# A change to a kernel

A Trainium2 kernel in raw Bass. Each change is traced through the code before it is run; then its result is given, and at the end why.

## The inputs

From the reference program:

~~~python
D_MODEL = 1024
BATCH = 1
SEQ = 1024
DEPTH = 1
CHUNK = 64
HEAD_DIM = 64
N_HEADS_A = 8
N_KV_A = 2
GROUP_A = N_HEADS_A // N_KV_A
N_HEADS_B = 8
WIDTH_A = N_HEADS_A * HEAD_DIM
KV_WIDTH_A = N_KV_A * HEAD_DIM
WIDTH_B = N_HEADS_B * HEAD_DIM
MIX_WIDTH = WIDTH_A + WIDTH_B
WINDOW = 128
WIN_CHUNKS = WINDOW // CHUNK
BAND = WIN_CHUNKS * CHUNK
NUM_BUCKETS = 32
MAX_DISTANCE = 128
Q_BLOCK = 128
EPS = 1e-6
NEG_INF = -1e30
IN_SIZES = (WIDTH_A, KV_WIDTH_A, KV_WIDTH_A, WIDTH_A, WIDTH_B, WIDTH_B, WIDTH_B, WIDTH_B, N_HEADS_B)
IN_WIDTH = sum(IN_SIZES)
SPLITS = tuple(int(v) for v in np.cumsum(IN_SIZES)[:-1])
kernel_name = "hymba_swa_sinks_fox_gated_hybrid"
_drawn_inputs = setup_inputs
def setup_inputs(seed: int = 0) -> dict:
    key = jax.random.key(seed)
    ks = jax.random.split(key, 12)
    f32 = jnp.float32
    x = jax.random.normal(ks[0], (BATCH, SEQ, D_MODEL), f32)
    norm_gain = 1.0 + 0.05 * jax.random.normal(ks[1], (DEPTH, D_MODEL), f32)
    w_in = jax.random.normal(ks[2], (DEPTH, D_MODEL, IN_WIDTH), f32) * D_MODEL ** -0.5
    b_forget = 1.0 + 0.1 * jax.random.normal(ks[3], (DEPTH, N_HEADS_B), f32)
    q_norm_a = 1.0 + 0.05 * jax.random.normal(ks[4], (DEPTH, HEAD_DIM), f32)
    k_norm_a = 1.0 + 0.05 * jax.random.normal(ks[5], (DEPTH, HEAD_DIM), f32)
    q_norm_b = 1.0 + 0.05 * jax.random.normal(ks[6], (DEPTH, HEAD_DIM), f32)
    k_norm_b = 1.0 + 0.05 * jax.random.normal(ks[7], (DEPTH, HEAD_DIM), f32)
    sinks = 0.5 * jax.random.normal(ks[8], (DEPTH, N_HEADS_A), f32)
    rel_bias_table = 0.5 * jax.random.normal(ks[9], (NUM_BUCKETS, N_HEADS_A), f32)
    w_out = jax.random.normal(ks[10], (DEPTH, MIX_WIDTH, D_MODEL), f32) * MIX_WIDTH ** -0.5
    return {"x": x, "norm_gain": norm_gain, "w_in": w_in, "b_forget": b_forget,
            "q_norm_a": q_norm_a, "k_norm_a": k_norm_a, "q_norm_b": q_norm_b, "k_norm_b": k_norm_b,
            "sinks": sinks, "rel_bias_table": rel_bias_table, "w_out": w_out}
def setup_inputs(seed=0):
    import zlib
    import numpy as np
    out = dict(_drawn_inputs(seed))
    spreads = {}
    factors = {'b_forget': 4.281,
     'q_norm_a': 8.0,
     'k_norm_a': 8.0,
     'q_norm_b': 6.853,
     'k_norm_b': 7.403,
     'sinks': 8.0,
     'rel_bias_table': 2.797}
    for name, (base, spread) in spreads.items():
        noise = np.random.default_rng([zlib.crc32(name.encode()), seed]).standard_normal(out[name].shape)
        drawn = base * np.exp(spread * noise) if base else spread * noise
        out[name] = __import__('jax').numpy.asarray(drawn.astype(out[name].dtype))
    for name, factor in factors.items():
        out[name] = (out[name] * factor).astype(out[name].dtype)
    return out
~~~

## The kernel

This version passes the check below. Parts that the changes do not touch are left out, as marked.

~~~python
from contextlib import ExitStack
import numpy as np
import concourse.bass as bass
from concourse import mybir
F32 = mybir.dt.float32
F32R = mybir.dt.float32r
BF16 = mybir.dt.bfloat16
ALU = mybir.AluOpType
ACT = mybir.ActivationFunctionType
AX = mybir.AxisListType
P = 128
SEQ = 1024
DM = 1024
HD = 64
NH = 8
WID = NH * HD
NT = SEQ // P
NK = DM // P
NP = NH // 2
PAIR = 2 * HD
CHUNK = 64
KEYS_A = 192
BUCKETS = 32
TOEP = 320
EPS = 1e-6
BIG = 1e30
KV = 2 * 2 * HD
QA, KA, GA, QB, KB, VB, GB, FB = 0, 512, 768, 1280, 1792, 2304, 2816, 3328
CHUNKS = [QA, QB, KB, VB, GA, GB]
BANKS = 4
TILE_B = [7, 1, 5, 3, 6, 0, 4, 2]
LAG = 2
def hybrid_layer(nc, x, norm_gain, w_in, b_forget, q_norm_a, k_norm_a, q_norm_b, k_norm_b,
                 sinks, rel_table, w_out, one_hot, toep_dram, c_dram, out):
    with ExitStack() as ctx:
        at = [16512]
        def place(name, shape, dt, offset=None):
            size = int(np.prod(shape[1:])) * (2 if dt == BF16 else 4)
            o = at[0] if offset is None else offset
            if offset is None:
                at[0] += (size + 31) // 32 * 32
            return nc.alloc_sbuf_tensor_at(name, shape, dt, offset=o)
        def region(size):
            o = at[0]
            at[0] += size
            return o
        def sem(name):
            return ctx.enter_context(nc.semaphore(name))
# ... lines 49 to 52 left out
        r_vb = region(16384)
        r_ka = region(8192)
        r_vabias = region(4096 + 6176)
        r_work = region(12288)
# ... lines 57 to 64 left out
        v_a = place("v_a", [P, NT, PAIR], F32, r_vabias)
# ... lines 66 to 72 left out
        fe = place("fe", [NH, SEQ], F32, r_qk + 16384 + 4096)
        f_ones = place("f_ones", [NH, SEQ], F32, r_qk + 16384 + 8192)
        c_row = place("c_row", [NH, SEQ], F32, r_qk + 16384 + 12288)
        sq = place("sq", [P, 2, 512], F32, r_work)
        qn = place("qn", [P, 4, 512], F32, r_work + 4096)
        ge = place("ge", [P, 2, 512], F32, r_work)
        gate_b = place("gate_b", [P, NT, 1024], F32, r_hhi)
        stq_a = place("stq_a", [P, SEQ], F32, r_vb)
        stk_a = place("stk_a", [P, SEQ], F32, r_vb + 4096)
        prob_a = place("prob_a", [P, 4, 256], F32, r_vb + 8192)
        pT_a = place("pT_a", [P, 2, 256], F32, r_vb + 12288)
        stb_a = place("stb_a", [P, 2, KEYS_A + 1], F32, r_vb + 14336)
        hT_spare = place("hT_spare", [P, NT, 2, 512], F32, r_hhi)
        q_raw = hT_spare[:, 0:2, 1, :]
        q_hl0 = place("q_hl0", [P, 2, 512], F32R, r_raw)
        k_hi0 = place("k_hi0", [P, 2, 512], F32R, r_raw + 4096)
        k_lo0 = place("k_lo0", [P, 2, 512], F32R, r_vabias + 4096)
        k_raw0 = place("k_raw0", [P, 2, 512], F32, r_vabias + 4096)
        hT_spare_r = place("hT_spare_r", [P, NT, 2, 512], F32R, r_hhi)
        q_hl = [q_hl0[:, :, :], hT_spare_r[:, 2:4, 1, :]]
        k_hi = [k_hi0[:, :, :], hT_spare_r[:, 4:6, 1, :]]
        k_lo = [k_lo0[:, :, :], hT_spare_r[:, 6:8, 1, :]]
        k_raw = [k_raw0[:, :, :], hT_spare[:, 6:8, 1, :]]
# ... lines 96 to 115 left out
        def columns(n):
            cols[0] += n
            return small[:, cols[0] - n:cols[0]]
# ... lines 119 to 126 left out
        ps = nc.alloc_psum_tensor("ps", [P, 8, 512], F32)
        def prob_b(u):
            n = (TILE_B[u % 8] + 1) * P
            return (prob_big if u % 2 == 0 else prob_small)[:, (u // 2) % 2, 0:n]
        def scores_b(u):
            b = 0 if u % 2 == 0 else 2 + (u // 2) % 2
            return ps[:, b:b + 2 - u % 2, :].rearrange("p b s -> p (b s)")
        def slot_b(u):
            return 8 * ((u // 8) % 2) + TILE_B[u % 8]
        def is_last(p):
            return isinstance(p, int) and p == NP
        s_x = [sem(f"x_in{i}") for i in range(4)]
# ... lines 139 to 143 left out
        s_ck, s_wo = sem("c_keys_in"), sem("wo_in")
# ... lines 145 to 150 left out
        s_proj, s_evac = sem("projected"), sem("projection_read")
        s_sq, s_ss, s_rt, s_rs = sem("squared"), sem("squares_summed"), sem("root_set"), sem("rstd_set")
        s_T, s_Te = sem("qk_turned"), sem("qk_stored")
        s_gsc = sem("gains_scaled")
        s_f, s_fT, s_fa, s_fd = sem("f_tok_set"), sem("f_turned"), sem("f_act"), sem("f_dve")
        s_tb, s_tbe, s_fl, s_fle, s_bias = (sem("toep_row_made"), sem("toep_row_set"), sem("bias_flipped"),
                                            sem("bias_read"), sem("bias_masked"))
        s_ge, s_gd = sem("gate_exp"), sem("gate_chain")
        s_padz = sem("prob_pad_zero")
        s_st = [sem("head0_staged"), sem("head1_staged")]
        s_qkhi, s_qklo = sem("q_k_hi_set"), sem("q_k_lo_set")
        s_S, s_L, s_E = sem("scores_made"), sem("scores_biased"), sem("exponentials_set")
        s_PT0, s_PT1 = sem("probs_turned0"), sem("probs_turned1")
        s_pa, s_pd = sem("probs_T_by_act"), sem("probs_T_by_dve")
        s_O, s_y = sem("pv_made"), sem("y_written")
        s_ee, s_dt, s_rd = sem("sink_exp"), sem("denominator_set"), sem("denominator_inverted")
        s_yo, s_ga = sem("y_unscaled"), sem("y_a_gated")
        s_wohi, s_wolo = sem("wo_hi_set"), sem("wo_lo_set")
        s_yT, s_yhi, s_ylo = sem("y_turned"), sem("yT_hi_set"), sem("yT_lo_set")
        s_op, s_osb = sem("out_made"), sem("out_added")
        block = ctx.enter_context(nc.Block())
        def f32(ap):
            return ap.bitcast(F32)
        def chunk_cols(n):
            return CHUNKS[n - 1]
        @block.sync
        def _(sp):
            def load_x(t):
                if t >= 4:
                    sp.wait_ge(s_xT, 2 * (t - 4) + 2)
                sp.dma_start(xs[:, t % 4, :], x[t * P:(t + 1) * P, :]).then_inc(s_x[t % 4], 16)
            def load_w(n, half):
                if n >= 1:
                    sp.wait_ge(s_wlo, NK * (n - 1) + 4 * half + 4)
                c = chunk_cols(n)
                sp.dma_start(w_raw[:, 4 * half:4 * half + 4, :],
                             w_in[512 * half:512 * half + 512, c:c + 512].rearrange("(k p) c -> p k c", p=P)
                             ).then_inc(s_w[half], 16)
            load_x(0)
            sp.dma_start(gain_row[:, :], norm_gain.partition_broadcast(P)).then_inc(s_gain, 16)
            for half in range(2):
                rows = w_in[512 * half:512 * half + 512, :]
                sp.dma_start(w_raw[:, 4 * half:4 * half + 4, 0:KV],
                             rows[:, KA:KA + KV].rearrange("(k p) c -> p k c", p=P)).then_inc(s_w[half], 16)
                sp.dma_start(w_raw[:, 4 * half:4 * half + 4, KV:KV + NH],
                             rows[:, FB:FB + NH].rearrange("(k p) c -> p k c", p=P)).then_inc(s_w[half], 16)
            for t in range(1, NT):
                load_x(t)
# ... lines 199 to 207 left out
            def head_rows(r):
                return slice(r * HD, (r + 1) * HD)
            def stage_a(p, r):
                rows = head_rows(r)
                for dst, src in ((stq_a[rows, :], qkT[rows, 0, bass.ds(p, 1), :]),
                                 (stk_a[rows, :], kTa[rows, bass.ds(p // 2, 1), :]),
                                 (stb_a[:, r, :], bias_a[:, bass.ds(p * 2 + r, 1), :])):
                    sp.dma_start(dst, src.rearrange("p a s -> p (a s)")).then_inc(s_st[r], 16)
            def stage_b(p, r):
                for half in range(2):
                    for dst, which in ((k_raw[r], 2), (q_raw, 1)):
                        src = qkT[head_rows(r), which, bass.ds(p, 1), :].rearrange("p a (c s) -> p (a c) s", c=2)
                        sp.dma_start(dst[head_rows(half), :, :], src).then_inc(s_st[r], 16)
                sp.dma_start(c_keys[:, r:r + 1, :], c_dram[bass.ds(p * 2 + r, 1), :].partition_broadcast(P)
                             ).then_inc(s_st[r], 16)
            def load_wo(k):
                sp.dma_start(wo_raw[:, :], w_out[bass.ds(k * P, P), :]).then_inc(s_wo, 16)
            for n in range(2, 4):
                load_w(n, 0)
# ... lines 227 to 234 left out
            with sp.Fori(1, NP) as p:
                for r in range(2):
                    sp.wait_ge(s_L, p * 16 + (8 * r - 8))
                    stage_a(p, r)
            load_w(6, 0)
            load_w(6, 1)
            sp.wait_ge(s_cw, 16)
            sp.wait_ge(s_wlo, 7 * NK)
            sp.wait_ge(s_proj, 6 * NT + 2)
            stage_b(0, 0)
            load_wo(0)
            sp.wait_ge(s_proj, 7 * NT)
            sp.wait_ge(s_qklo, 2)
            stage_b(0, 1)
            with sp.Fori(1, NP) as p:
                sp.wait_ge(s_L, p * 16 + 56)
                stage_b(p, 0)
                sp.wait_ge(s_wolo, p * 2 - 1)
                load_wo(p * 2 - 1)
                sp.wait_ge(s_L, p * 16 + 64)
                stage_b(p, 1)
                sp.wait_ge(s_wolo, p * 2)
                load_wo(p * 2)
            sp.wait_ge(s_wolo, NK - 1)
            load_wo(NK - 1)
            for t in range(NT):
                if t == 0:
                    for r in range(2):
                        sp.wait_ge(s_st[r], (48 + 80) * NP)
                if t >= 2:
                    sp.wait_ge(s_osb, 2 * (t - 2) + 2)
# ... lines 266 to 269 left out
            sp.wait_ge(s_osb, 2 * NT)
            sp.dma_start(out[(NT - 1) * P:, :], o_sb[:, (NT - 1) % 2, :]).then_inc(s_o[(NT - 1) % 2], 16)
            sp.wait_ge(s_o[0], 16 * NT // 2)
            sp.wait_ge(s_o[1], 16 * NT // 2)
        @block.gpsimd
        def _(pool):
            nc.gpsimd.memset(ident[:, :], 0.0).then_inc(s_zero, 1)
            nc.gpsimd.memset(flip[:, :], 0.0).then_inc(s_zero, 1)
            nc.gpsimd.memset(mask_h[:, :], 0.0).then_inc(s_zero, 1)
            nc.gpsimd.memset(prob_a[:, :, 0:CHUNK], 0.0).then_inc(s_padz, 1)
            pool.wait_ge(s_zero, 3)
            nc.gpsimd.affine_select(out=ident[:, :], in_=ident[:, :], compare_op=ALU.not_equal, fill=1.0,
                                    base=0, pattern=[[-1, P]], channel_multiplier=1).then_inc(s_cst, 1)
            nc.gpsimd.affine_select(out=flip[:, :], in_=flip[:, :], compare_op=ALU.not_equal, fill=1.0,
                                    base=-(P - 1), pattern=[[1, P]], channel_multiplier=1).then_inc(s_cst, 1)
            nc.gpsimd.affine_select(out=mask_h[:, :], in_=mask_h[:, :], compare_op=ALU.is_ge, fill=BIG,
                                    base=0, pattern=[[-1, P]], channel_multiplier=1).then_inc(s_cst, 1)
            pool.wait_ge(s_cst, 3)
            nc.gpsimd.tensor_copy(ident_h[:, :], ident[:, :]).then_inc(s_cst, 1)
            parts = pool.alloc_register("wo_parts")
            pool.reg_mov(parts, 16)
            pool.wait_ge(s_proj, 7 * NT)
            with pool.Fori(0, NK) as k:
                hi, lo = (w[:, bass.ds(k, 1), :].rearrange("p a c -> p (a c)") for w in (wo_hi, wo_lo))
                pool.wait_ge(s_wo, parts)
                pool.reg_add(parts, parts, 16)
                nc.gpsimd.tensor_copy(hi, wo_raw[:, :]).then_inc(s_wohi, 1)
                pool.wait_ge(s_wohi, k + 1)
                nc.gpsimd.tensor_tensor(lo, wo_raw[:, :], f32(hi), ALU.subtract).then_inc(s_wolo, 1)
        @block.scalar
        def _(act):
            for dst, src in ((g_raw[:, 0:1], q_norm_a), (g_raw[:, 1:2], q_norm_b), (g_raw[:, 2:3], k_norm_b),
                             (g_raw[:, 3:4], k_norm_a)):
                for half in range(2):
                    act.dma_start(dst[half * HD:(half + 1) * HD, :], src.rearrange("a d -> d a")).then_inc(s_small, 16)
            act.dma_start(sink[:, :], sinks.partition_broadcast(P)).then_inc(s_small, 16)
            act.dma_start(bf[:, :], b_forget.partition_broadcast(P)).then_inc(s_small, 16)
            act.dma_start(table[:, :], rel_table).then_inc(s_hot, 16)
            act.dma_start(hot[:, :], one_hot).then_inc(s_hot, 16)
            def split_hi(n, cols, ks):
                for k in ks:
                    if isinstance(n, int) and n == 0:
                        act.wait_ge(s_w[k // 4], 32)
                    else:
                        act.wait_ge(s_w[k // 4], n * 16 + 32)
                        if k < NK - 1:
                            act.wait_ge(s_wused, n * (NK - 1) + (k - NK + 2))
                        else:
                            act.wait_ge(s_proj, n * NT)
                    nc.scalar.copy(w_hi[:, k, 0:cols], w_raw[:, k, 0:cols]).then_inc(s_whi, 1)
            def square_x(t):
                act.wait_ge(s_x[t % 4], 16 * (t // 4 + 1))
                nc.scalar.activation(x_sq[:, :], xs[:, t % 4, :], ACT.Square,
                                     accum_out=x_ss[:, t:t + 1]).then_inc(s_xsq, 1)
                act.wait_ge(s_xsq, t + 1)
                if t == 0:
                    act.wait_ge(s_gsc, 1)
                nc.scalar.activation(x_rt[:, t:t + 1], x_ss[:, t:t + 1], ACT.Sqrt, scale=1.0 / DM,
                                     bias=eps_t[:, 0:1]).then_inc(s_xrt, 1)
            def hT_high(t):
                for b in range(2):
                    act.wait_ge(s_xT, 2 * t + b + 1)
                    nc.scalar.copy(hT_hi[:, t, 4 * b:4 * b + 4, :],
                                   ps[:, 6 + b, :].rearrange("p (k c) -> p k c", k=4)).then_inc(s_hhi, 1)
            def norm_roots(j, t, groups):
                act.wait_ge(s_proj, j + 1)
                if not (isinstance(j, int) and j < 2):
                    act.wait_ge(s_ss, j - 1)
                nc.scalar.activation(sq[:, t % 2, 0:groups * HD], ps[:, t % BANKS, 0:groups * HD],
                                     ACT.Square).then_inc(s_sq, 1)
                act.wait_ge(s_ss, j + 1)
                nc.scalar.activation(rt[:, t % 2, 0:groups], ss[:, t % 2, 0:groups], ACT.Sqrt, scale=1.0 / HD,
                                     bias=eps_t[:, 0:1]).then_inc(s_rt, 1)
            def store_ka(j):
                act.wait_ge(s_T, j + 1)
                nc.scalar.activation(kTa[:, :, j * P:(j + 1) * P],
                                     ps[:, 4 + j % 2, 0:2 * P].rearrange("p (g c) -> p g c", g=2),
                                     ACT.Copy, scale=g_sc[:, 3:4]).then_inc(s_Te, 1)
            def store_qk(which, j, t):
                act.wait_ge(s_T, j + 1)
                nc.scalar.activation(qkT[:, bass.ds(which, 1), :, t * P:(t + 1) * P].rearrange("p a b c -> p (a b) c"),
                                     ps[:, 4 + t % 2, :].rearrange("p (g c) -> p g c", g=NP),
                                     ACT.Copy, scale=g_sc[:, bass.ds(which, 1)]).then_inc(s_Te, 1)
# ... lines 353 to 401 left out
            def exp_scores(p, u, base, pr, slot):
                act.wait_ge(s_L, p * 16 + (base + u + 1))
                nc.scalar.activation(pr, pr, ACT.Exp, scale=-1.0, bias=mx[:, slot:slot + 1],
                                     accum_out=den[:, slot:slot + 1]).then_inc(s_E, 1)
            def exp_sink(p, g):
                nc.scalar.activation(es[:, 4 * g:4 * g + 4], mx[:, 4 * g:4 * g + 4], ACT.Exp,
                                     bias=sink[:, bass.ds(p * 2 + g // 2, 1)]).then_inc(s_ee, 1)
            def store_probs_a(p, u, first):
                act.wait_ge(s_PT0, p * 8 + (u // 2 + 1))
                if not (first and u < 2):
                    act.wait_ge(s_O, p * 16 + (u - 1))
                o = 0 if u % 8 else P
                nc.scalar.copy(pT_a[:, 0, o:256], ps[:, 4, o:256]).then_inc(s_pa, 1)
            def attend_a(p, first):
                for s in range(16):
                    if s % 2 == 0 and not (first and s < 2):
                        store_probs_a(p, s - 2, first)
                    c0 = 0 if s % 8 else CHUNK
                    exp_scores(p, s, 0, prob_a[:, s % 4, CHUNK + c0:256], s)
                    if s % 4 == 0 and s > 0:
                        exp_sink(p, s // 4 - 1)
                    if s == 0 and not first:
                        exp_sink(p - 1, 3)
            attend_a(0, True)
            with act.Fori(1, NP) as p:
                attend_a(p, False)
            store_probs_a(NP, -2, False)
            exp_sink(NP - 1, 3)
            def split_high(p, r, part):
                act.wait_ge(s_st[r], p * 80 + (48 * NP + 80))
                nc.scalar.copy((k_hi, q_hl)[part][r], (k_raw[r], q_raw)[part]).then_inc(s_qkhi, 1)
            split_hi(5, 512, range(NK))
            for t in range(2 * NT):
                if t == NT - 1:
                    split_hi(6, 512, [NK - 1])
                act.wait_ge(s_proj, 5 * NT + t + 1)
                if t >= 2:
                    act.wait_ge(s_evac, 5 * NT + t - 1)
                nc.scalar.activation(ge[:, t % 2, :], ps[:, t % BANKS, :], ACT.Sigmoid).then_inc(s_ge, 1)
                if t == NT + 5:
# ... lines 442 to 445 left out
            def store_probs_b(p, u):
                nb = min(4, TILE_B[u % 8] + 1)
                act.wait_ge(s_PT0, p * 16 + (32 + u + 1))
                act.wait_ge(s_O, p * 16 + (64 + u - 1))
                nc.scalar.copy(pT_b[:, u % 2, 0:nb, :],
                               ps[:, 4, 0:nb * P].rearrange("p (k c) -> p k c", k=nb)).then_inc(s_pa, 1)
            def attend_b(p, units):
                for u in units:
                    if not (u in (0, 1) and isinstance(p, int)):
                        store_probs_b(p, u - 2)
                    exp_scores(p, u, 64, prob_b(u), slot_b(u))
                    if u % 8 in (4, 5) and not is_last(p):
                        split_high(p, 0 if u < 0 else 1, u % 2)
# ... lines 459 to 472 left out
        def _(dve):
            nc.vector.memset(eps_t[:, :], EPS).then_inc(s_gsc, 1)
            def scale_gains():
                dve.wait_ge(s_small, 160)
                nc.vector.tensor_scalar(g_sc[:, 0:2], g_raw[:, 0:2], -(HD ** -0.5), None, ALU.mult)
                nc.vector.tensor_copy(g_sc[:, 2:4], g_raw[:, 2:4])
                nc.vector.tensor_scalar(bias_a[:, :, KEYS_A], sink[:, :], -1.0, None, ALU.mult).then_inc(s_gsc, 1)
            def split_lo(n, cols, ks):
                for k in ks:
                    dve.wait_ge(s_whi, n * NK + (k + 1))
                    nc.vector.tensor_tensor(w_lo[:, k, 0:cols], w_raw[:, k, 0:cols], f32(w_hi[:, k, 0:cols]),
                                            ALU.subtract).then_inc(s_wlo, 1)
            def norm_x(t):
                dve.wait_ge(s_xrt, t + 1)
                nc.vector.reciprocal(x_rs[:, t:t + 1], x_rt[:, t:t + 1]).then_inc(s_xrs, 1)
                dve.wait_ge(s_xrs, t + 1)
                if t == 0:
                    dve.wait_ge(s_gain, 16)
                nc.vector.scalar_tensor_tensor(out=xs[:, t % 4, :], in0=xs[:, t % 4, :], scalar=x_rs[:, t:t + 1],
                                               in1=gain_row[:, :], op0=ALU.mult, op1=ALU.mult).then_inc(s_xn, 1)
            def hT_low(t):
                for b in range(2):
                    dve.wait_ge(s_hhi, 2 * t + b + 1)
                    nc.vector.tensor_tensor(hT_lo[:, t, 4 * b:4 * b + 4, :],
                                            ps[:, 6 + b, :].rearrange("p (k c) -> p k c", k=4),
                                            f32(hT_hi[:, t, 4 * b:4 * b + 4, :]), ALU.subtract).then_inc(s_hlo, 1)
            def rstd(j, t, groups):
                dve.wait_ge(s_sq, j + 1)
                nc.vector.tensor_reduce(ss[:, t % 2, 0:groups],
                                        sq[:, t % 2, 0:groups * HD].rearrange("p (g d) -> p g d", d=HD),
                                        AX.X, ALU.add).then_inc(s_ss, 1)
                dve.wait_ge(s_rt, j + 1)
                nc.vector.reciprocal(rs[:, t % 2, 0:groups], rt[:, t % 2, 0:groups]).then_inc(s_rs, 1)
                dve.wait_ge(s_rs, j + 1)
            def scaled(j, t):
                rstd(j, t, NH)
                dve.wait_ge(s_T, j - 3)
                nc.vector.tensor_tensor(qn[:, t % 4, :].rearrange("p (g d) -> p g d", d=HD),
                                        ps[:, t % BANKS, :].rearrange("p (g d) -> p g d", d=HD),
                                        rs[:, t % 2, :].unsqueeze(2).to_broadcast([P, NH, HD]),
                                        ALU.mult).then_inc(s_evac, 1)
# ... lines 514 to 544 left out
            for t in range(NT):
# ... lines 546 to 550 left out
                if t == 1:
                    for half in range(2):
                        dve.wait_ge(s_fT, half + 1)
                        last = nc.vector.tensor_copy(fz[:, half * 512:half * 512 + 512], ps[0:NH, 6 + half, :])
                    last.then_inc(s_fd, 1)
# ... lines 556 to 559 left out
                if t == 4:
                    dve.wait_ge(s_fa, 2)
                    nc.vector.scalar_tensor_tensor(out=fz[:, :], in0=fz[:, :], scalar=0.0, in1=fe[:, :],
                                                   op0=ALU.min, op1=ALU.subtract).then_inc(s_fd, 1)
                    dve.wait_ge(s_fd, 3)
                    nc.vector.tensor_tensor_scan(c_row[:, :], f_ones[:, :], fz[:, :], 0.0,
# ... lines 566 to 572 left out
                if t == 5:
                    dve.wait_ge(s_fle, 4)
                    nc.vector.memset(bias_a[0:CHUNK, :, 2 * CHUNK:3 * CHUNK], BIG).then_inc(s_bias, 1)
                    nc.vector.memset(bias_a[CHUNK:P, :, 0:CHUNK], BIG).then_inc(s_bias, 1)
            with dve.Fori(2, 4) as n:
                for t in range(NT):
# ... lines 579 to 581 left out
                    if t == NT - 2:
                        split_lo(n + 1, 512, range(NK - 1))
            dve.wait_ge(s_padz, 1)
            scored = dve.alloc_register("scored")
            dve.reg_mov(scored, 1)
            def next_scores():
                dve.wait_ge(s_S, scored)
                dve.reg_add(scored, scored, 1)
            def head_of(which, p, r):
                return (qkT[:, which, bass.ds(p, 1), :].rearrange("p a s -> p (a s)")
                        .rearrange("p (t c) -> p t c", c=PAIR)[:, :, r * HD:(r + 1) * HD])
            def finish_a(p, g):
                c = slice(4 * g, 4 * g + 4)
                dve.wait_ge(s_ee, p * 4 + (g + 1))
                nc.vector.tensor_tensor(dt_[:, c], den[:, c], es[:, c], ALU.add).then_inc(s_dt, 1)
                dve.wait_ge(s_dt, p * 4 + (g + 1))
                nc.vector.reciprocal(rd[:, c], dt_[:, c]).then_inc(s_rd, 1)
                dve.wait_ge(s_rd, p * 4 + (g + 1))
                if g == 0:
                    dve.wait_ge(s_st[1], p * 48 + 48)
                dve.wait_ge(s_O, p * 16 + (4 * g + 4))
                o = ps[:, 6 + g % 2, :].rearrange("p (t c) -> p t c", t=4)[:, :, bass.ds((p // 2) * HD, HD)]
                nc.vector.tensor_tensor(head_of(0, p, g // 2)[:, 4 * (g % 2):4 * (g % 2) + 4, :], o,
                                        rd[:, c].unsqueeze(2).to_broadcast([P, 4, HD]), ALU.mult).then_inc(s_y, 1)
            def attend_a(p, first):
                for s in range(16):
                    if s % 4 == 3 and not (first and s < 7):
                        finish_a(p if s >= 7 else p - 1, (s // 4 - 1) % 4)
                    r, c0 = s // 8, 0 if s % 8 else CHUNK
                    if s % 8 == 0:
                        dve.wait_ge(s_st[r], p * 48 + 48)
                    if not (first and s < 4):
                        dve.wait_ge(s_PT0 if s % 2 == 0 else s_PT1, p * 8 + ((s - 4) // 2 + 1))
                    next_scores()
                    nc.vector.tensor_tensor_reduce(
                        prob_a[:, s % 4, CHUNK + c0:256], ps[:, s % 4, c0:KEYS_A], stb_a[:, r, c0:KEYS_A],
                        1.0, stb_a[:, r, KEYS_A:KEYS_A + 1], ALU.add, ALU.min, mx[:, s:s + 1]).then_inc(s_L, 1)
                    if s % 2 == 1 and not (first and s < 2):
                        store_probs_a(p, s - 2, first)
            def store_probs_a(p, u, first):
                dve.wait_ge(s_PT1, p * 8 + (u // 2 + 1))
                if not (first and u < 2):
                    dve.wait_ge(s_O, p * 16 + (u - 1))
                nc.vector.tensor_copy(pT_a[:, 1, :], ps[:, 5, 0:256]).then_inc(s_pd, 1)
            attend_a(0, True)
            with dve.Fori(1, NP) as p:
                attend_a(p, False)
            store_probs_a(NP, -1, False)
            finish_a(NP - 1, 3)
            def split_low(p, r, part):
                dve.wait_ge(s_qkhi, p * 4 + (2 * r + part + 1))
                rows = slice(0, P) if part == 0 else slice(HD, P)
                hi, raw = ((k_hi, q_hl)[part][r][rows, :, :], (k_raw[r], q_raw)[part][rows, :, :])
                lo = k_lo[r] if part == 0 else hi
                nc.vector.tensor_tensor(lo, raw, f32(hi), ALU.subtract).then_inc(s_qklo, 1)
            for t in range(NT):
                if t == NT - 1:
                    split_lo(5, 512, [NK - 1])
                dve.wait_ge(s_proj, 4 * NT + t + 1)
                nc.vector.tensor_copy(v_b[:, t, :], ps[:, t % BANKS, :]).then_inc(s_evac, 1)
                if t == NT - 2:
                    split_lo(5, 512, range(NK - 1))
            for t in range(2 * NT):
                e = ge[:, t % 2, :]
# ... lines 646 to 663 left out
            def finish_b(p, g):
                pair, r, odd = p if g >= 0 else p - 1, (g // 2) % 2, 1 - g % 2
                def own(tiles):
                    return tiles.rearrange("p (t o) d -> p t o d", o=2)[:, :, odd, :]
                dve.wait_ge(s_O, p * 16 + (64 + 4 * g + 4))
                d, q = (a[:, 8 * r:8 * r + 8].rearrange("p (t o) -> p t o", o=2)[:, :, odd] for a in (den, rd))
                nc.vector.reciprocal(q, d).then_inc(s_rd, 1)
                dve.wait_ge(s_rd, p * 4 + (4 * NP + g + 1))
                o = ps[:, 6 + g % 2, :].rearrange("p (t c) -> p t c", t=4)[:, :, r * HD:(r + 1) * HD]
                y = own(head_of(1, pair, r))
                nc.vector.tensor_tensor(y, o, q.unsqueeze(2).to_broadcast([P, 4, HD]), ALU.mult).then_inc(s_yo, 1)
                dve.wait_ge(s_yo, p * 4 + (g + 1))
                gate = own(gate_b[:, :, bass.ds(pair * PAIR + r * HD, HD)])
                nc.vector.tensor_tensor(y, y, gate, ALU.mult).then_inc(s_y, 1)
            def store_probs_b(p, u):
                nb = TILE_B[u % 8] - 3
                dve.wait_ge(s_PT1, p * 8 + (32 + u // 2 + 1))
                dve.wait_ge(s_O, p * 16 + (64 + u - 1))
                nc.vector.tensor_copy(pT_b[:, u % 2, 4:4 + nb, :],
                                      ps[:, 5, 0:nb * P].rearrange("p (k c) -> p k c", k=nb)).then_inc(s_pd, 1)
            def attend_b(p, units):
                for u in units:
                    lead = isinstance(p, int) and u >= 0
                    if u % 4 == 3 and not (lead and u < 7):
                        finish_b(p, (u - 7) // 4)
                    r, n = (u // 8) % 2, (TILE_B[u % 8] + 1) * P
                    if not (lead and u < 4):
                        dve.wait_ge(s_PT0, p * 16 + (32 + u - 3))
                        if u % 2 == 0:
                            dve.wait_ge(s_PT1, p * 8 + (32 + u // 2 - 1))
                    next_scores()
                    nc.vector.tensor_tensor_reduce(
                        prob_b(u), scores_b(u)[:, 0:n], c_keys[:, r, 0:n], 1.0, 3e38, ALU.add, ALU.min,
                        mx[:, slot_b(u):slot_b(u) + 1]).then_inc(s_L, 1)
                    if u % 2 == 0 and not (lead and u < 2):
                        store_probs_b(p, u - 2)
                    if u % 8 in (4, 5) and not is_last(p):
                        split_low(p, 0 if u < 0 else 1, u % 2)
            dve.wait_ge(s_evac, 7 * NT)
            attend_b(0, range(8))
            with dve.Fori(1, NP) as p:
                attend_b(p, range(-8, 8))
            attend_b(NP, range(-8, 0))
            store_probs_b(NP, -2)
            finish_b(NP, -1)
            for t in range(NT + 1):
                if t < NT:
                    for b in range(2):
                        dve.wait_ge(s_yhi, 2 * t + b + 1)
                        nc.vector.tensor_tensor(yT_lo[:, t % 2, 4 * b:4 * b + 4, :],
                                                ps[:, 4 + b, :].rearrange("p (k c) -> p k c", k=4),
                                                f32(yT_hi[:, t % 2, 4 * b:4 * b + 4, :]), ALU.subtract).then_inc(s_ylo, 1)
                if t >= 1:
                    r = t - 1
# ... lines 718 to 725 left out
        def _(pe):
            def turn(dst, src):
                return nc.tensor.transpose(dst, src, ident[:, :])
            def turn_x(t):
                pe.wait_ge(s_xn, t + 1)
                if t == 0:
                    pe.wait_ge(s_cst, 4)
                for b in range(2):
                    if t >= 1:
                        pe.wait_ge(s_hlo, 2 * (t - 1) + b + 1)
                    for k in range(4):
                        last = turn(ps[:, 6 + b, k * P:(k + 1) * P], xs[:, t % 4, (4 * b + k) * P:(4 * b + k + 1) * P])
                    last.then_inc(s_xT, 1)
            def project(n, t, j, cols, first):
                if not (first and t < BANKS):
                    pe.wait_ge(s_evac, j - BANKS + 1)
                for k in range(NK):
                    if t == 0:
                        pe.wait_ge(s_whi, n * NK + k + 1)
                        pe.wait_ge(s_wlo, n * NK + k + 1)
                    for i, (h, w) in enumerate(((hT_hi, w_hi), (hT_hi, w_lo), (hT_lo, w_hi))):
                        mm = nc.tensor.matmul(ps[:, t % BANKS, 0:cols], h[:, t, k, :], w[:, k, 0:cols],
                                              start=(k == 0 and i == 0), stop=(k == NK - 1 and i == 2))
                    if t == NT - 1 and k < NK - 1:
                        mm.then_inc(s_wused, 1)
                mm.then_inc(s_proj, 1)
            def turn_qk(j, t, blocks, early=False):
                pe.wait_ge(s_evac, j + 1)
                if not early:
                    pe.wait_ge(s_Te, j - 1)
                for g in range(blocks):
                    last = turn(ps[:, 4 + t % 2, g * P:(g + 1) * P], qn[:, t % 4, g * P:(g + 1) * P])
                last.then_inc(s_T, 1)
            for s in range(NT + 1):
                if s < NT:
                    turn_x(s)
                if s == 3:
                    pe.wait_ge(s_hot, 32)
                    pe.wait_ge(s_hlo, 8)
                    nc.tensor.matmul(ps[0:NH, 7, 0:TOEP], table[:, :], hot[:, :], start=True, stop=True).then_inc(s_tb, 1)
                    pe.wait_ge(s_tbe, 1)
                if s >= 1:
# ... lines 768 to 772 left out
            for t in range(NT):
# ... lines 774 to 785 left out
                if t in (3, 5):
# ... lines 787 to 789 left out
                    for i in range(t - 3, t - 1):
                        if t == 5:
                            pe.wait_ge(s_fle, i - 1)
                        nc.tensor.matmul(ps[:, 6 + i % 2, 0:2 * KEYS_A], flip[:, :],
                                         toep[:, 2 * i:2 * i + 2, :].rearrange("p h s -> p (h s)"),
                                         start=True, stop=True).then_inc(s_fl, 1)
            with pe.Fori(2, 4) as n:
                for t in range(NT):
                    j = n * NT + t
                    project(n, t, j, 512, False)
                    turn_qk(j - LAG, (t - LAG) % NT, NP)
            def scores_a(p, u, first):
                r, t = u // 8, u % 8
                k0, c0 = (t * P - CHUNK, 0) if t else (0, CHUNK)
                if t == 0:
                    pe.wait_ge(s_st[r], p * 48 + 48)
                if first and u < 4:
                    pe.wait_ge(s_evac, 3 * NT + 5 + u)
                else:
                    pe.wait_ge(s_L, p * 16 + (u - 3))
                nc.tensor.matmul(ps[:, u % 4, c0:KEYS_A], stq_a[r * HD:(r + 1) * HD, t * P:(t + 1) * P],
                                 stk_a[r * HD:(r + 1) * HD, k0:(t + 1) * P],
                                 start=True, stop=True).then_inc(s_S, 1)
            def turn_probs_a(p, u, first):
                pe.wait_ge(s_E, p * 16 + (u + 1))
                if first and u < 2:
                    pe.wait_ge(s_Te, 4 * NT - 1 + u)
                else:
                    pe.wait_ge(s_pa if u % 2 == 0 else s_pd, p * 8 + u // 2)
                for b in range(0 if u % 8 else 1, 2):
                    last = turn(ps[:, 4 + u % 2, b * P:(b + 1) * P], prob_a[:, u % 4, b * P:(b + 1) * P])
                last.then_inc(s_PT0 if u % 2 == 0 else s_PT1, 1)
            def weigh_a(p, u, first):
                t = u % 8
                pe.wait_ge(s_pa if u % 2 == 0 else s_pd, p * 8 + (u // 2 + 1))
                g = (u // 4) % 4
                if u % 4 == 0 and not (first and u < 8):
                    pe.wait_ge(s_y, p * 4 + (u // 4 - 1))
                for b in range(0 if t else 1, 2):
                    last = nc.tensor.matmul(ps[:, 6 + g % 2, (u % 4) * PAIR:(u % 4 + 1) * PAIR],
                                            pT_a[:, u % 2, b * P:(b + 1) * P], v_a[:, t - 1 + b, :],
                                            start=(b == 0 or t == 0), stop=(b == 1))
                last.then_inc(s_O, 1)
            def attend_a(p, first):
                for s in range(16):
                    scores_a(p, s, first)
                    if first and s < 2:
                        turn_qk(4 * NT - 2 + s, NT - 2 + s, NP)
                    else:
                        turn_probs_a(p, s - 2, first)
                    if not (first and s < 3):
                        weigh_a(p, s - 3, first)
            attend_a(0, True)
            with pe.Fori(1, NP) as p:
                attend_a(p, False)
            turn_probs_a(NP, -2, False)
            weigh_a(NP, -3, False)
            turn_probs_a(NP, -1, False)
            weigh_a(NP, -2, False)
            weigh_a(NP, -1, False)
            with pe.Fori(4, 7) as n:
                for t in range(NT):
                    project(n, t, n * NT + t, 512, False)
            def scores_b_made(p, u, lead):
                r, i = (u // 8) % 2, TILE_B[u % 8]
                if u % 8 == 0:
                    pe.wait_ge(s_qklo, p * 4 + (2 * (u // 8) + 2))
                if lead and u in (0, 1, 3):
                    pe.wait_ge(s_evac, 7 * NT - 2 + (u + 1) // 2)
                else:
                    pe.wait_ge(s_L, p * 16 + (64 + u - (1 if u % 2 == 0 else 3)))
                q = q_hl[r][:, i // 4, (i % 4) * P:(i % 4 + 1) * P]
                n, banks = (i + 1) * P, scores_b(u)
                for c in range(0, n, 512):
                    w = min(512, n - c)
                    for k in (k_hi, k_lo):
                        nc.tensor.matmul(banks[:, c:c + w], q, k[r][:, c // 512, 0:w],
                                         start=(k is k_hi), stop=(k is k_lo))
                nc.tensor.matmul(banks[:, i * P:n], ident_h[:, :], mask_h[:, :],
                                 start=False, stop=True, skip_group_check=True).then_inc(s_S, 1)
            def turn_probs_b(p, u):
                nb = TILE_B[u % 8] + 1
                pe.wait_ge(s_E, p * 16 + (64 + u + 1))
                pe.wait_ge(s_pa, p * 16 + (32 + u))
                for k in range(min(4, nb)):
                    last = turn(ps[:, 4, k * P:(k + 1) * P], prob_b(u)[:, k * P:(k + 1) * P])
                last.then_inc(s_PT0, 1)
                if nb > 4:
                    pe.wait_ge(s_pd, p * 8 + (32 + u // 2))
                    for k in range(4, nb):
                        last = turn(ps[:, 5, (k - 4) * P:(k - 3) * P], prob_b(u)[:, k * P:(k + 1) * P])
                    last.then_inc(s_PT1, 1)
            def weigh_b(p, u):
                i = TILE_B[u % 8]
                pe.wait_ge(s_pa, p * 16 + (32 + u + 1))
                if i > 3:
                    pe.wait_ge(s_pd, p * 8 + (32 + u // 2 + 1))
                if u % 4 == 0:
                    pe.wait_ge(s_y, p * 4 + (4 * NP + u // 4 - 1))
                pair = p if u >= 0 else p - 1
                o = ps[:, 6 + (u // 4) % 2, (i // 2) * PAIR:(i // 2 + 1) * PAIR]
                for k in range(i + 1):
                    last = nc.tensor.matmul(o, pT_b[:, u % 2, k, :], v_b[:, k, bass.ds(pair * PAIR, PAIR)],
                                            start=(k == 0), stop=(k == i))
                last.then_inc(s_O, 1)
            def attend_b(p, units):
                for u in units:
                    lead = isinstance(p, int) and u >= 0
                    scores_b_made(p, u, lead)
                    if not (lead and u < 2):
                        turn_probs_b(p, u - 2)
                    if not (lead and u < 3):
                        weigh_b(p, u - 3)
# ... lines 903 to 911 left out
            def turn_y(t):
                for b in range(2):
                    if t >= 1:
                        pe.wait_ge(s_ylo, 2 * (t - 1) + b + 1)
                    for k in range(4):
                        last = turn(ps[:, 4 + b, k * P:(k + 1) * P], qkT[:, b, k, t * P:(t + 1) * P])
                    last.then_inc(s_yT, 1)
# ... lines 919 to 936 left out
def bucket_one_hot():
    rel = np.arange(TOEP) - (KEYS_A - 1)
    half, exact = BUCKETS // 2, BUCKETS // 4
    n = np.abs(rel)
    f = np.float32
    large = exact + (np.log(np.maximum(n, 1).astype(f) / f(exact)) / f(np.log(16.0)) * f(half - exact)).astype(np.int32)
    bucket = np.where(rel > 0, half, 0) + np.where(n < exact, n, np.minimum(large, half - 1))
    return (bucket[None, :] == np.arange(BUCKETS)[:, None]).astype(np.float32)
def kernel(**inputs):
# ... lines 946 to 954 left out
    args = [nc.dram_tensor(n, a.shape, F32, kind="ExternalInput").ap() for n, a in arrays.items()]
    toep_dram = nc.dram_tensor("toep_rows", (NH, TOEP), F32).ap()
    c_dram = nc.dram_tensor("c_rows", (NH, SEQ), F32).ap()
    out = nc.dram_tensor("out_0_dram", (SEQ, DM), F32, kind="ExternalOutput").ap()
# ... lines 959 to 962 left out
~~~

## The check

Each version is built for the chip and then run in the instruction-level simulator with its race detector on. The run must end, and the outputs must be finite and agree with the reference within bounds. A version can fail by a data race, a semaphore race, a deadlock, NaN or inf, wrong values, a read of memory that it has not written, or a refusal by the build. The simulator fills memory that was never written with NaN and refuses most reads of bytes that still belong to an earlier tile.

## Change 1, to the kernel above

~~~diff
--- before.py
+++ after.py
@@ -79,9 +79,9 @@
         gate_b = place("gate_b", [P, NT, 1024], F32, r_hhi)
         stq_a = place("stq_a", [P, SEQ], F32, r_vb)
         stk_a = place("stk_a", [P, SEQ], F32, r_vb + 4096)
-        prob_a = place("prob_a", [P, 4, 256], F32, r_vb + 8192)
-        pT_a = place("pT_a", [P, 2, 256], F32, r_vb + 12288)
-        stb_a = place("stb_a", [P, 2, KEYS_A + 1], F32, r_vb + 14336)
+        prob_a = place("prob_a", [P, 4, 256], F32, r_work)
+        pT_a = place("pT_a", [P, 4, 256], F32, r_vb + 8192)
+        stb_a = place("stb_a", [P, 2, KEYS_A + 1], F32, r_vb + 12288)
         hT_spare = place("hT_spare", [P, NT, 2, 512], F32, r_hhi)
         q_raw = hT_spare[:, 0:2, 1, :]
         q_hl0 = place("q_hl0", [P, 2, 512], F32R, r_raw)
@@ -158,7 +158,7 @@
         s_ge, s_gd = sem("gate_exp"), sem("gate_chain")
         s_padz = sem("prob_pad_zero")
         s_st = [sem("head0_staged"), sem("head1_staged")]
-        s_qkhi, s_qklo = sem("q_k_hi_set"), sem("q_k_lo_set")
+        s_khi, s_klo, s_qhi, s_qlo = sem("k_hi_set"), sem("k_lo_set"), sem("q_hi_set"), sem("q_lo_set")
         s_S, s_L, s_E = sem("scores_made"), sem("scores_biased"), sem("exponentials_set")
         s_PT0, s_PT1 = sem("probs_turned0"), sem("probs_turned1")
         s_pa, s_pd = sem("probs_T_by_act"), sem("probs_T_by_dve")
@@ -244,14 +244,14 @@
             stage_b(0, 0)
             load_wo(0)
             sp.wait_ge(s_proj, 7 * NT)
-            sp.wait_ge(s_qklo, 2)
+            sp.wait_ge(s_qlo, 1)
             stage_b(0, 1)
             with sp.Fori(1, NP) as p:
-                sp.wait_ge(s_L, p * 16 + 56)
+                sp.wait_ge(s_L, p * 16 + 57)
                 stage_b(p, 0)
                 sp.wait_ge(s_wolo, p * 2 - 1)
                 load_wo(p * 2 - 1)
-                sp.wait_ge(s_L, p * 16 + 64)
+                sp.wait_ge(s_L, p * 16 + 65)
                 stage_b(p, 1)
                 sp.wait_ge(s_wolo, p * 2)
                 load_wo(p * 2)
@@ -276,7 +276,6 @@
             nc.gpsimd.memset(ident[:, :], 0.0).then_inc(s_zero, 1)
             nc.gpsimd.memset(flip[:, :], 0.0).then_inc(s_zero, 1)
             nc.gpsimd.memset(mask_h[:, :], 0.0).then_inc(s_zero, 1)
-            nc.gpsimd.memset(prob_a[:, :, 0:CHUNK], 0.0).then_inc(s_padz, 1)
             pool.wait_ge(s_zero, 3)
             nc.gpsimd.affine_select(out=ident[:, :], in_=ident[:, :], compare_op=ALU.not_equal, fill=1.0,
                                     base=0, pattern=[[-1, P]], channel_multiplier=1).then_inc(s_cst, 1)
@@ -286,16 +285,39 @@
                                     base=0, pattern=[[-1, P]], channel_multiplier=1).then_inc(s_cst, 1)
             pool.wait_ge(s_cst, 3)
             nc.gpsimd.tensor_copy(ident_h[:, :], ident[:, :]).then_inc(s_cst, 1)
-            parts = pool.alloc_register("wo_parts")
-            pool.reg_mov(parts, 16)
-            pool.wait_ge(s_proj, 7 * NT)
-            with pool.Fori(0, NK) as k:
+            pool.wait_ge(s_ss, 4 * NT)
+            nc.gpsimd.memset(prob_a[:, :, 0:CHUNK], 0.0).then_inc(s_padz, 1)
+            parts, staged0, staged1, heads = (pool.alloc_register(n) for n in ("wo_parts", "staged0", "staged1", "heads"))
+            for q, first in ((parts, 32), (staged0, 48 * NP + 160), (staged1, 48 * NP + 160), (heads, 3)):
+                pool.reg_mov(q, first)
+            def wait_next(semaphore, q, step, known):
+                if known is None:
+                    pool.wait_ge(semaphore, q)
+                    pool.reg_add(q, q, step)
+                else:
+                    pool.wait_ge(semaphore, known)
+            def split_q(r, known=True):
+                wait_next(s_st[r], (staged0, staged1)[r], 80, 48 * NP + 80 if known else None)
+                nc.gpsimd.tensor_copy(q_hl[r], q_raw).then_inc(s_qhi, 1)
+                wait_next(s_qhi, heads, 1, r + 1 if known else None)
+                low = q_hl[r][HD:P, :, :]
+                nc.gpsimd.tensor_tensor(low, q_raw[HD:P, :, :], f32(low), ALU.subtract).then_inc(s_qlo, 1)
+            def split_wo(k):
                 hi, lo = (w[:, bass.ds(k, 1), :].rearrange("p a c -> p (a c)") for w in (wo_hi, wo_lo))
-                pool.wait_ge(s_wo, parts)
-                pool.reg_add(parts, parts, 16)
+                wait_next(s_wo, parts, 16, 16 * (k + 1) if isinstance(k, int) else None)
                 nc.gpsimd.tensor_copy(hi, wo_raw[:, :]).then_inc(s_wohi, 1)
                 pool.wait_ge(s_wohi, k + 1)
                 nc.gpsimd.tensor_tensor(lo, wo_raw[:, :], f32(hi), ALU.subtract).then_inc(s_wolo, 1)
+            split_q(0)
+            pool.wait_ge(s_proj, 7 * NT)
+            split_q(1)
+            split_wo(0)
+            with pool.Fori(1, NP) as p:
+                split_q(0, False)
+                split_wo(p * 2 - 1)
+                split_q(1, False)
+                split_wo(p * 2)
+            split_wo(NK - 1)
         @block.scalar
         def _(act):
             for dst, src in ((g_raw[:, 0:1], q_norm_a), (g_raw[:, 1:2], q_norm_b), (g_raw[:, 2:3], k_norm_b),
@@ -408,10 +430,10 @@
                                      bias=sink[:, bass.ds(p * 2 + g // 2, 1)]).then_inc(s_ee, 1)
             def store_probs_a(p, u, first):
                 act.wait_ge(s_PT0, p * 8 + (u // 2 + 1))
-                if not (first and u < 2):
-                    act.wait_ge(s_O, p * 16 + (u - 1))
+                if not (first and u < 4):
+                    act.wait_ge(s_O, p * 16 + (u - 3))
                 o = 0 if u % 8 else P
-                nc.scalar.copy(pT_a[:, 0, o:256], ps[:, 4, o:256]).then_inc(s_pa, 1)
+                nc.scalar.copy(pT_a[:, u % 4, o:256], ps[:, 4, o:256]).then_inc(s_pa, 1)
             def attend_a(p, first):
                 for s in range(16):
                     if s % 2 == 0 and not (first and s < 2):
@@ -427,9 +449,9 @@
                 attend_a(p, False)
             store_probs_a(NP, -2, False)
             exp_sink(NP - 1, 3)
-            def split_high(p, r, part):
+            def split_high(p, r, half):
                 act.wait_ge(s_st[r], p * 80 + (48 * NP + 80))
-                nc.scalar.copy((k_hi, q_hl)[part][r], (k_raw[r], q_raw)[part]).then_inc(s_qkhi, 1)
+                nc.scalar.copy(k_hi[r][:, half, :], k_raw[r][:, half, :]).then_inc(s_khi, 1)
             split_hi(5, 512, range(NK))
             for t in range(2 * NT):
                 if t == NT - 1:
@@ -605,8 +627,8 @@
                                         rd[:, c].unsqueeze(2).to_broadcast([P, 4, HD]), ALU.mult).then_inc(s_y, 1)
             def attend_a(p, first):
                 for s in range(16):
-                    if s % 4 == 3 and not (first and s < 7):
-                        finish_a(p if s >= 7 else p - 1, (s // 4 - 1) % 4)
+                    if s % 4 == 0 and not (first and s < 8):
+                        finish_a(p if s >= 8 else p - 1, (s // 4 - 2) % 4)
                     r, c0 = s // 8, 0 if s % 8 else CHUNK
                     if s % 8 == 0:
                         dve.wait_ge(s_st[r], p * 48 + 48)
@@ -620,20 +642,19 @@
                         store_probs_a(p, s - 2, first)
             def store_probs_a(p, u, first):
                 dve.wait_ge(s_PT1, p * 8 + (u // 2 + 1))
-                if not (first and u < 2):
-                    dve.wait_ge(s_O, p * 16 + (u - 1))
-                nc.vector.tensor_copy(pT_a[:, 1, :], ps[:, 5, 0:256]).then_inc(s_pd, 1)
+                if not (first and u < 4):
+                    dve.wait_ge(s_O, p * 16 + (u - 3))
+                nc.vector.tensor_copy(pT_a[:, u % 4, :], ps[:, 5, 0:256]).then_inc(s_pd, 1)
             attend_a(0, True)
             with dve.Fori(1, NP) as p:
                 attend_a(p, False)
+            finish_a(NP - 1, 2)
             store_probs_a(NP, -1, False)
             finish_a(NP - 1, 3)
-            def split_low(p, r, part):
-                dve.wait_ge(s_qkhi, p * 4 + (2 * r + part + 1))
-                rows = slice(0, P) if part == 0 else slice(HD, P)
-                hi, raw = ((k_hi, q_hl)[part][r][rows, :, :], (k_raw[r], q_raw)[part][rows, :, :])
-                lo = k_lo[r] if part == 0 else hi
-                nc.vector.tensor_tensor(lo, raw, f32(hi), ALU.subtract).then_inc(s_qklo, 1)
+            def split_low(p, r, half):
+                dve.wait_ge(s_khi, p * 4 + (2 * r + half + 1))
+                nc.vector.tensor_tensor(k_lo[r][:, half, :], k_raw[r][:, half, :], f32(k_hi[r][:, half, :]),
+                                        ALU.subtract).then_inc(s_klo, 1)
             for t in range(NT):
                 if t == NT - 1:
                     split_lo(5, 512, [NK - 1])
@@ -697,8 +718,8 @@
                         mx[:, slot_b(u):slot_b(u) + 1]).then_inc(s_L, 1)
                     if u % 2 == 0 and not (lead and u < 2):
                         store_probs_b(p, u - 2)
-                    if u % 8 in (4, 5) and not is_last(p):
-                        split_low(p, 0 if u < 0 else 1, u % 2)
+                    if u % 8 in (5, 6) and not is_last(p):
+                        split_low(p, 0 if u < 0 else 1, (u + 1) % 2)
             dve.wait_ge(s_evac, 7 * NT)
             attend_b(0, range(8))
             with dve.Fori(1, NP) as p:
@@ -827,7 +848,7 @@
                     pe.wait_ge(s_y, p * 4 + (u // 4 - 1))
                 for b in range(0 if t else 1, 2):
                     last = nc.tensor.matmul(ps[:, 6 + g % 2, (u % 4) * PAIR:(u % 4 + 1) * PAIR],
-                                            pT_a[:, u % 2, b * P:(b + 1) * P], v_a[:, t - 1 + b, :],
+                                            pT_a[:, u % 4, b * P:(b + 1) * P], v_a[:, t - 1 + b, :],
                                             start=(b == 0 or t == 0), stop=(b == 1))
                 last.then_inc(s_O, 1)
             def attend_a(p, first):
@@ -837,23 +858,24 @@
                         turn_qk(4 * NT - 2 + s, NT - 2 + s, NP)
                     else:
                         turn_probs_a(p, s - 2, first)
-                    if not (first and s < 3):
-                        weigh_a(p, s - 3, first)
+                    if not (first and s < 4):
+                        weigh_a(p, s - 4, first)
             attend_a(0, True)
             with pe.Fori(1, NP) as p:
                 attend_a(p, False)
-            turn_probs_a(NP, -2, False)
-            weigh_a(NP, -3, False)
-            turn_probs_a(NP, -1, False)
-            weigh_a(NP, -2, False)
-            weigh_a(NP, -1, False)
+            for u in (-2, -1):
+                turn_probs_a(NP, u, False)
+                weigh_a(NP, u - 2, False)
+            for u in (-2, -1):
+                weigh_a(NP, u, False)
             with pe.Fori(4, 7) as n:
                 for t in range(NT):
                     project(n, t, n * NT + t, 512, False)
             def scores_b_made(p, u, lead):
                 r, i = (u // 8) % 2, TILE_B[u % 8]
                 if u % 8 == 0:
-                    pe.wait_ge(s_qklo, p * 4 + (2 * (u // 8) + 2))
+                    pe.wait_ge(s_qlo, p * 2 + (u // 8 + 1))
+                    pe.wait_ge(s_klo, p * 4 + (2 * (u // 8) + 2))
                 if lead and u in (0, 1, 3):
                     pe.wait_ge(s_evac, 7 * NT - 2 + (u + 1) // 2)
                 else:
~~~

### Trace

1. The hunks, in order.
- Placement: `prob_a` moves to `r_work` (bytes 0 to 4095); `pT_a` grows to 4 slots at `r_vb + 8192`; `stb_a` moves to `r_vb + 12288`.
- `s_qkhi`, `s_qklo` become `s_khi`, `s_klo`, `s_qhi`, `s_qlo`.
- SP: `stage_b(0, 1)` waits `s_qlo >= 1`; the `s_L` waits become `p*16+57` and `p*16+65`.
- GpSimd: the `prob_a` memset moves behind `s_ss >= 32`; new `split_q` writes `q_hl[r]` from `q_raw`; `split_wo` is interleaved with it.
- ScalarE: `store_probs_a` uses slot `u % 4` and `s_O >= p*16+u-3`; `split_high` copies one half of k.
- VectorE: `finish_a` runs at `s % 4 == 0`; `store_probs_a` as on ScalarE; `finish_a(NP-1, 2)` is added; `split_low` handles k halves at `u % 8` in (5, 6).
- PE: `weigh_a` reads slot `u % 4` with lag 4; the tail is reordered; `scores_b_made` waits `s_qlo` and `s_klo`.

2. Layout of `r_vb` (16384 bytes). `pT_a` is 4×256×4 = 4096 bytes, at 8192 to 12287. `stb_a` is 2×193×4 = 1544 bytes, at 12288 to 13831. Both fit, with no overlap.

3. `prob_a` now aliases `sq` and `ge` (2×512×4 = 4096 bytes at `r_work`); `qn` starts at +4096 and is clear. Is `sq` finished before the memset? `rstd` increments `s_ss` once per j, j = 0 to 31, so 32 marks the last reduce of `sq`. That reduce waited `s_sq >= 32`. `pool.wait_ge(s_ss, 4 * NT)` orders the memset behind both. `dve.wait_ge(s_padz, 1)` comes after those reduces in VectorE's stream, so no cycle forms. Columns 64 to 255 are written by `tensor_tensor_reduce` after that same wait.

4. Do transposes read unwritten `prob_a` columns? Slot 0 at s = 0 writes columns 128 to 255, and `turn_probs_a` turns only b = 1 for `u % 8 == 0`. At s = 4 columns 64 to 255 are written and 0 to 63 hold the memset's zeros under the name `prob_a`. All reads are covered.

5. `ge` after `prob_a`. The first Sigmoid waits `s_proj >= 41`. Projections n = 4 to 6 follow the last `turn_probs_a` on PE. The Trainium skill, in "PSUM — Partial Sum Buffer", states that matmuls start and complete in program order, so the last read of `prob_a` is complete. That transpose waited `s_E >= 64`, which covers the ScalarE and VectorE writes. The alias closes on `s_proj`.

6. `pT_a` slots. With U = 16p+u, the store into slot U % 4 must follow `weigh_a` of U−4, which makes `s_O` = U−3; the wait is `p*16+u-3`. Trip p = 0, u = 4: `s_O >= 1`. Trip p = 1, u = −2 (U = 14): slot 2, `s_O >= 11`, after weigh 10. Tail `store_probs_a(NP, -1)`: U = 63, `s_O >= 60`, after weigh 59, slot 3. `weigh_a` waits `s_pa` or `s_pd >= p*8+u//2+1`: p = 1, u = −4 gives 7, the seventh even store, U = 12. Correct.

7. `finish_a` at s finishes units s−8 to s−5. It needs `s_O >= s-4`: weigh s−5, issued in PE step s−1, which needs scores s−1 (`s_L >= s-4`), turn s−3 (`s_E >= s-2`) and `s_pd` of units up to s−5, stored at VectorE step s−3. It needs `s_ee`: `exp_sink` for that group follows ScalarE step s−4. All precede VectorE step s. Weigh s waits `s_y` for this finish and runs at PE step s+4. No cycle in the loop.

8. Are `mx`, `den`, `es` overwritten early? Trip p = 1, s = 0 finishes group (0, 2), then writes `mx[0]`. Group (0, 0) was finished at s = 8 after its `s_ee` wait, so the sink read of `mx[0:4]` is done. Group (0, 3) is finished at p = 1, s = 4, while `mx[12]` and `den[12]` are rewritten at s = 12. `es[0:4]` is rewritten at p = 1, s = 4, behind `s_L >= 21`, long after its finish.

9. Phase A tail. `finish_a(3, 2)` needs `s_O >= 60` (weigh 59, PE step 15), `s_ee >= 15` and `s_dt >= 15`: the loops ran 2+12 = 14 finishes, so this is the fifteenth. Weigh 59 needs `s_pd` of unit 59, stored at step 13. PE then does turn 62, weigh 60 (`s_y >= 14`, given at s = 12), turn 63 (`s_pd >= 31`, unit 61, stored at s = 15), weigh 61, 62, 63. Weigh 63 needs `s_pd >= 32`, stored after `finish_a(3, 2)`, which needs nothing later. The totals 16, 32, 32 and 64 that phase B assumes hold.

10. GpSimd counts. `s_st[r]` is 192 after phase A; each `stage_b` adds 5×16 = 80. Known waits are 272; registers run 352, 432, 512, equal to `(48 + 80) * NP`. `s_qhi` waits run 1, 2, then 3 to 8. `parts` runs 32 up to 112 for k = 1 to 6; k = 7 waits 128. PE waits `s_qlo >= p*2+u//8+1`: 1 at (0, 0), 2 at (1, −8), 3 at (1, 0), 8 at (4, −8). All match.

11. `q_raw` is one buffer for both heads. Does `stage_b(1, 0)` overwrite it before `split_q(1)` has read it? It waits `s_L >= 73`, the reduce of B unit 8, whose scores waited `s_qlo >= 2` and `s_klo >= 4`. The value 72 would not carry this; 73 does. `stage_b(1, 1)` waits 81, unit 16, behind `s_qlo >= 3`. `stage_b(0, 1)` waits `s_qlo >= 1`. `q_hl[0]` is rewritten after staging, so after scores 0 to 7. The subtract waits `s_qhi` on its own copy.

12. Can `s_L >= 73` deadlock? Unit 8 needs `stage_b(0, 1)`, already issued. Unit 16 needs `split_q(0)` of p = 1, behind `split_wo(0)`, whose load is issued. SP's `s_wolo >= 1` follows `split_wo(0)`; `s_wolo >= 2` follows `load_wo(1)`. In ScalarE, `split_high(1, 0, ·)` at unit 12 waits staging that needs only unit 8. The chain is acyclic.

13. `split_low` at u = 5, 6 uses half 0, 1 with `s_khi >= 3, 4` for (0, 1), given at ScalarE units 4, 5. At p = 1, u = −3, −2: r = 0, halves 0, 1, waits 5, 6. In-place `k_lo` over `k_raw` follows the copy of the same half. `s_klo` reaches 4 before unit 8.

14. Legality. GpSimd's operands are all SBUF. Both inputs of the subtract start at partition 64. The copy is F32 in, F32R out; the Trainium skill does not say whether GpSimd refuses that, and the declared type of `wo_hi` is left out.

15. Left out: the lead calls for pair 0, head 0 on ScalarE (lines 442 to 445) and VectorE (646 to 663). The diff leaves them unchanged, and the printed counts need two increments each of `s_khi` and `s_klo` there.

16. No fault follows from the printed lines. The riskiest new accesses are the restaging of `q_raw`, closed by `sp.wait_ge(s_L, p * 16 + 57)` with PE's `s_qlo` wait, and the `prob_a` alias, closed by `s_ss >= 32` and `s_proj`. The residual risk is the F32R write on GpSimd and the unseen lead calls. The version should pass.

Verdict before the run: it passes the check (chance of passing: 77 in 100).

### Result

The version failed with a data race.

~~~text
RaceCondition: Serialization hazard (Pool instruction with Q7 core 0 reading SBUF partitions 64-79 then Pool instruction with Q7 core 4 reading SBUF partitions 64-79): the earlier instruction is Pool instruction #17 and engine Pool is only synchronized with Pool instructions through #16 when the current instruction issues; two Q7 cores both reading, or both writing, the same 16 SBUF partitions at the same time can corrupt data and hang the Pool engine (seen on trn2 hardware). Make the Pool engine wait for the earlier instruction's completion before it issues the current one.
Earlier instruction:
I-385 :  PL TensorTensor wait:S[q_hi_set]>=2 out=[dt.float32r@hT_spare_r_82_set+526848:[[8192, 64], [1024, 2], [1, 512]]] in=[dt.float32@hT_spare_77_set+524800:[[8192, 64], [1024, 2], [1, 512]], dt.float32@hT_spare_r_82_set+526848:[[8192, 64], [1024, 2], [1, 512]]] op=AluOpType.subtract  update:S[q_lo_set]++1
Current instruction:
I-387 :  PL TensorCopy wait:S[wo_in]>=16 out=[dt.float32r@wo_hi_87_set:[[8192, 128], [1, 1024]]] in=[dt.float32@wo_raw_89_set:[[1024, 128], [1, 1024]]]  update:S[wo_hi_set]++1
~~~

## Trying a fix

The earlier line, I-385, is the subtract of `split_q(1)` from change 1: it waits `q_hi_set` >= 2 and works on `HD:P`, 64 partitions. Its Q7 cores count from partition 64, so core 0 reads 64-79. The current line, I-387, is the copy of `split_wo(0)`, waiting `wo_in` >= 16; it starts at partition 0, so core 4 reads 64-79. Only `s_wo` stands between them, and `load_wo(0)` does not follow that subtract. The loop repeats the slip before `split_wo(p * 2 - 1)` and `split_wo(p * 2)`. Each needs Pool to wait for its latest `s_qlo`: 2, then `p * 2 + 1` and `p * 2 + 2`. Waits at the calls suit this better than one inside `split_wo`, where `k + 2` would ask 9 of 8 increments at k = 7. After `split_q(0)` outside the loop, `s_st[1]` already follows `s_qlo >= 1`.

~~~diff
--- before.py
+++ after.py
@@ -312,9 +312,12 @@
             pool.wait_ge(s_proj, 7 * NT)
             split_q(1)
+            pool.wait_ge(s_qlo, 2)
             split_wo(0)
             with pool.Fori(1, NP) as p:
                 split_q(0, False)
+                pool.wait_ge(s_qlo, p * 2 + 1)
                 split_wo(p * 2 - 1)
                 split_q(1, False)
+                pool.wait_ge(s_qlo, p * 2 + 2)
                 split_wo(p * 2)
             split_wo(NK - 1)
~~~

Every subtract that starts at partition 64 now completes before Pool issues the next copy from partition 0. The waits ask for 2, then 3 to 8, each already issued by Pool itself, so they add no cycle. Before the subtract, `s_qhi` covers the copy and the work ahead of it. The remaining risk is a second fault in phase B, whose loops the stopped run had not reached, or in the left-out lead calls; the printed orders and counts make it smaller. Chance of passing: 85 in 100.

The patched version passed the check.

The run confirms that the build and the check accept the patched version; it was not run on a chip. The three `s_qlo` waits cure the fault and give up only the overlap of each subtract with the next `wo` copy. None was run alone, so the two loop waits rest on the printed order. No other printed place needs mending: outside the loop, `split_q(0)` is followed by a copy that is already ordered behind its subtract.

## Why change 1 failed

The rule comes from the message: two Q7 cores must not both read, or both write, the same 16 partitions at once, here even in different tensors. The Trainium skill, in "GPSIMD Engine Reference", agrees that consecutive Pool instructions are no barrier between cores. In the kernel before the change this subtract ran on VectorE, and the printed Pool instructions all started at partition 0. The message reports corruption and hangs on trn2.

The trace in hindsight. Step 14 saw the decisive fact, "Both inputs of the subtract start at partition 64", and used it only for legality. Step 11 ended at "The subtract waits `s_qhi` on its own copy", which checks the instruction before the subtract but not the one after. Step 10 matched the GpSimd counts, which hold, but did not ask whether neighbouring Pool instructions need an order.

The printed sequence `split_q(1)`, `split_wo(0)` shows a 64-partition instruction followed by a 128-partition one, with GpSimd never waiting on `s_qlo`. The skill's warning about Q7 cores running ahead was reason to list that neighbour.

Step 16's "No fault follows from the printed lines" is false: the unordered pair stands in the printed GpSimd code, and the step's list of riskiest accesses leaves it out. Its residual risks, the F32R write on GpSimd and the unseen lead calls, were not the fault: the patched version leaves both as they were and passes.

To carry over. When a change gives GpSimd an instruction whose start partition differs from that of a Pool instruction before or after it, count the Q7 cores from each start. Where different cores both read, or both write, the same 16 partitions, check that the later instruction is ordered behind the completion of the earlier one, even where they touch different tensors.
